# A change to a kernel

A Trainium2 kernel in Tile. Each change is traced through the code before it is run; then its result is given, and at the end why.

## The inputs

From the reference program:

~~~python
D_MODEL = 1024
BATCH = 1
SEQ = 512
DEPTH = 2
HEAD_DIM = 64
BLOCK = 128
A_HEADS = 8
A_KV_HEADS = 2
WINDOW = 128
B_HEADS = 8
FOX_BIAS_INIT = 3.0
C_HEADS = 8
IDX_HEADS = 4
IDX_DIM = 64
DSA_TOPK_MAX = 256
D_HEADS = 8
MLA_Q_RANK = 256
MLA_KV_RANK = 128
MLA_NOPE = 64
MLA_ROPE = 32
MLA_V = 64
ROPE_THETA = 10000.0
N_EXPERTS = 16
N_GROUPS = 4
EXPERTS_PER_GROUP = N_EXPERTS // N_GROUPS
TOPK_GROUPS = 1
TOPK_EXPERTS = 2
D_FF_EXPERT = 512
LN_EPS = 1e-5
RMS_EPS = 1e-6
ALPHA = (2 * DEPTH) ** 0.25
BETA = (8 * DEPTH) ** -0.25
N_EVEN = (DEPTH + 1) // 2
N_ODD = DEPTH // 2
MIX_WIDTH = A_HEADS * HEAD_DIM + B_HEADS * HEAD_DIM
EVEN_SIZES = (A_HEADS * HEAD_DIM, A_KV_HEADS * HEAD_DIM, A_KV_HEADS * HEAD_DIM,
              B_HEADS * HEAD_DIM, B_HEADS * HEAD_DIM, B_HEADS * HEAD_DIM, B_HEADS)
EVEN_VALUE_SLOTS = (2, 5)
ODD_VALUE_SLOTS = (2,)
kernel_name = 'hybrid_swa_fox_dsa_mla_grouped_moe_deepnorm'
_drawn_inputs = setup_inputs
def setup_inputs(seed: int = 0) -> dict:
    key = jax.random.key(seed)
    ks = jax.random.split(key, 20)
    nrm = lambda k, shape, scale: jax.random.normal(k, shape, jnp.float32) * scale
    even_in, odd_in = sum(EVEN_SIZES), sum(ODD_SIZES)
    ukv_scale = jnp.tile(jnp.concatenate([jnp.ones((MLA_NOPE,), jnp.float32),
                                          jnp.full((MLA_V,), BETA, jnp.float32)]), D_HEADS)
    return {
        'x': nrm(ks[0], (BATCH, SEQ, D_MODEL), 1.0),
        'even_w_in': nrm(ks[1], (N_EVEN, D_MODEL, even_in), D_MODEL ** -0.5) * _col_scale(EVEN_SIZES, EVEN_VALUE_SLOTS),
        'even_b_f': FOX_BIAS_INIT + nrm(ks[2], (N_EVEN, B_HEADS), 0.1),
        'even_sinks': nrm(ks[3], (N_EVEN, A_HEADS), 1.0),
        'odd_w_in': nrm(ks[4], (N_ODD, D_MODEL, odd_in), D_MODEL ** -0.5) * _col_scale(ODD_SIZES, ODD_VALUE_SLOTS),
        'odd_q_norm': 1.0 + nrm(ks[5], (N_ODD, MLA_Q_RANK), 0.02),
        'odd_kv_norm': 1.0 + nrm(ks[6], (N_ODD, MLA_KV_RANK), 0.02),
        'odd_w_uq': nrm(ks[7], (N_ODD, MLA_Q_RANK, D_HEADS * (MLA_NOPE + MLA_ROPE)), MLA_Q_RANK ** -0.5),
        'odd_w_ukv': nrm(ks[8], (N_ODD, MLA_KV_RANK, D_HEADS * (MLA_NOPE + MLA_V)), MLA_KV_RANK ** -0.5) * ukv_scale,
        'w_o': nrm(ks[9], (DEPTH, MIX_WIDTH, D_MODEL), MIX_WIDTH ** -0.5 * BETA),
        'ln_g': 1.0 + nrm(ks[10], (DEPTH, 2, D_MODEL), 0.02),
        'ln_b': nrm(ks[11], (DEPTH, 2, D_MODEL), 0.02),
        'router_w': nrm(ks[12], (D_MODEL, N_EXPERTS), D_MODEL ** -0.5),
        'router_b': nrm(ks[13], (N_EXPERTS,), 0.01),
        'moe_w_gate': nrm(ks[14], (DEPTH, N_EXPERTS, D_MODEL, D_FF_EXPERT), D_MODEL ** -0.5),
        'moe_w_up': nrm(ks[15], (DEPTH, N_EXPERTS, D_MODEL, D_FF_EXPERT), D_MODEL ** -0.5 * BETA),
        'moe_w_down': nrm(ks[16], (DEPTH, N_EXPERTS, D_FF_EXPERT, D_MODEL), D_FF_EXPERT ** -0.5 * BETA),
    }
def setup_inputs(seed=0):
    import zlib
    import numpy as np
    out = dict(_drawn_inputs(seed))
    spreads = {}
    factors = {'even_b_f': 56.952,
     'even_sinks': 5.367,
     'odd_q_norm': 8.0,
     'odd_kv_norm': 8.0,
     'odd_w_uq': 2.9}
    for name, (base, spread) in spreads.items():
        noise = np.random.default_rng([zlib.crc32(name.encode()), seed]).standard_normal(out[name].shape)
        drawn = base * np.exp(spread * noise) if base else spread * noise
        out[name] = jnp.asarray(drawn.astype(out[name].dtype))
    for name, factor in factors.items():
        out[name] = (out[name] * factor).astype(out[name].dtype)
    return out
~~~

## The kernel

This version passes the check below. Parts that the changes do not touch are left out, as marked.

~~~python
from contextlib import ExitStack, nullcontext
import numpy as np
import concourse.bass as bass
import concourse.tile as tile
from concourse import mybir
from concourse._compat import with_exitstack
F32 = mybir.dt.float32
F32R = mybir.dt.float32r
F16 = mybir.dt.float16
BF16 = mybir.dt.bfloat16
I32 = mybir.dt.int32
U32 = mybir.dt.uint32
AF = mybir.ActivationFunctionType
ALU = mybir.AluOpType
AX = mybir.AxisListType
PSUM = bass.MemoryType.PSUM
DRAM = bass.MemoryType.DRAM
D = 1024
S = 512
NT = 4
KD = 8
HD = 64
NE = 16
FF = 512
ALPHA = 4.0 ** 0.25
LN_EPS = 1e-5
RMS_EPS = 1e-6
NEG = -1.0e30
TAKEN = -3.0e38
CAP = 96
OOB = 2048.0
# ... lines 32 to 38 stand in the diff
WARM = 36
EVEN_ORDER = "a0 a1 a2 a3 o0 o1"
ODD_ORDER = "d0 q0 d1 q1 R0 d2 d3 r0 r1 t1 t2 t3 c0 c1 o0 o1 c2 c3"
ROUTE_ORDER = "y0 l0 y1 l1 y2 l2 y3 l3 r02 r23 r34"
TAIL_ORDER = ("p00 p10 p20 p30 / p01 c0 p11 c1 m0 m1 n02 p21 c2 p31 c3 e0 e1 m2 m3 n24 e2 e3",
              "p00 p10 / p20 p30 p01 c0 p11 c1 p21 c2 p31 c3 m0 m1 n04 e0 m2 e1 m3 e2 e3")
def rope_tables():
    half = 16
    inv = np.float32(10000.0) ** (-np.arange(half, dtype=np.float32) / np.float32(half))
    ang = np.arange(S, dtype=np.float32)[:, None] * inv[None, :].astype(np.float32)
    return np.ascontiguousarray(
        np.concatenate([np.cos(ang), np.sin(ang)], axis=1).astype(np.float32))
@with_exitstack
def trunk_kernel(ctx: ExitStack, tc, x_in, even_w_in, even_b_f, even_sinks, odd_w_in,
                 odd_q_norm, odd_kv_norm, odd_w_uq, odd_w_ukv, w_o, ln_g, ln_b, router_w,
                 router_b, moe_w_gate, moe_w_up, moe_w_down, rope_cs, out):
    nc = tc.nc
    V, A, G, T = nc.vector, nc.scalar, nc.gpsimd, nc.tensor
    const = ctx.enter_context(tc.tile_pool(name="const", bufs=1))
    dram = ctx.enter_context(tc.tile_pool(name="dram", bufs=1, space=DRAM))
    ps = ctx.enter_context(tc.tile_pool(name="ps", bufs=1, space=PSUM))
    hl = ctx.enter_context(tc.tile_pool(name="hl", bufs=4))
    wp = ctx.enter_context(tc.tile_pool(name="wp", bufs=3))
    sm = ctx.enter_context(tc.tile_pool(name="sm", bufs=2))
    xo = ctx.enter_context(tc.tile_pool(name="xo", bufs=1))
    class Rows:
        def __init__(self, tag, dt=F32R):
            self.t = [xo.tile([128, 4, S], dt, name=f"{tag}{j}", tag=f"{tag}{j}") for j in range(2)]
# ... lines 67 to 80 left out
    V.tensor_scalar(ident, jp, 0.0, None, op0=ALU.is_equal)
    tri = const.tile([128, 128], F32, name="tri")
    V.tensor_scalar(tri, jp, 0.0, None, op0=ALU.is_ge)
    tri16 = const.tile([128, 128], F16, name="tri16")
    V.tensor_scalar(tri16, jp, 0.0, None, op0=ALU.is_gt)
# ... lines 86 to 94 left out
    V.tensor_scalar(trib, jp, 0.0, NEG, op0=ALU.is_gt, op1=ALU.mult)
    idb = const.tile([128, 128], BF16, name="idb")
    V.tensor_scalar(idb, jp, 0.0, None, op0=ALU.is_equal)
# ... lines 98 to 100 left out
    V.tensor_tensor(out=wbias, in0=wbias, in1=ndist[:, 256:512], op=ALU.add)
# ... lines 102 to 124 left out
    in_order = [False]
    def first(ins):
        return tc.keep_in_program_order(ins) if in_order[0] else ins
    def wload(pieces, a, b, push=False):
        t = wp.tile([128, 2048], F32, name="wraw", tag="w")
        v = t[:, :a * b].rearrange("p (a b) -> p a b", a=a)
        for dst, src in pieces(v):
            with tc.issue_after(hold[0].ins) if hold[0] else nullcontext():
# ... lines 133 to 146 left out
    def ksplit(w, n, eng=V):
        rows = []
        for u in range(w.shape[1] // n):
            h, l = unit(w[:, u * n:(u + 1) * n, :], eng[u] if isinstance(eng, list) else eng)
            rows += [(h[:, j, :], l[:, j, :]) for j in range(n)]
        return rows
# ... lines 153 to 158 left out
        first(V.tensor_tensor(out=ldst, in0=src, in1=hdst.bitcast(F32), op=ALU.subtract))
    def rsqrt(var, eps, n, pin=lambda ins: ins):
# ... lines 161 to 163 left out
            c = new("rs_c")
            if n == 1:
                pin(V.scalar_tensor_tensor(out=c, in0=r, scalar=v, in1=r, op0=ALU.mult, op1=ALU.mult))
            else:
                pin(V.tensor_tensor(out=c, in0=r, in1=r, op=ALU.mult))
                pin(V.tensor_tensor(out=c, in0=c, in1=v, op=ALU.mult))
            return c
        v, h, q, p, r, o = new("rs_v"), new("rs_h"), new("rs_q", I32), new("rs_p"), new("rs_r"), new("rs_o", F32, 8)
        pin(V.tensor_scalar(v, var, eps, None, op0=ALU.add))
        pin(V.tensor_scalar(q, v.bitcast(I32), -0.5, float(0x5F3759DF), op0=ALU.mult, op1=ALU.add))
        pin(V.tensor_scalar(h, v, -0.5 * 0.375 ** 3, None, op0=ALU.mult))
        q = q.bitcast(F32)
        c = square(q, v)
        pin(V.scalar_tensor_tensor(out=p, in0=c, scalar=-10.0 / 3, in1=c, op0=ALU.add, op1=ALU.mult))
        pin(V.scalar_tensor_tensor(out=r, in0=p, scalar=5.0, in1=q, op0=ALU.add, op1=ALU.mult))
        c = square(r, h)
        pin(V.scalar_tensor_tensor(out=o, in0=c, scalar=1.5 * 0.375, in1=r, op0=ALU.add, op1=ALU.mult))
        return o
    def ln_stats(sts):
        n = len(sts)
        mv = sm.tile([128, n, 2], F32, name="mv", tag=f"mv{n}")
        for j, st in enumerate(sts):
            V.bn_aggr(mv[:, j, :], st)
        return mv, rsqrt(mv[:, :, 1], LN_EPS, n)
    def ln_apply(y, mu, rs, gb, bb):
        V.scalar_tensor_tensor(out=y, in0=y, scalar=mu, in1=gb, op0=ALU.subtract, op1=ALU.mult)
        V.scalar_tensor_tensor(out=y, in0=y, scalar=rs, in1=bb, op0=ALU.mult, op1=ALU.add)
    def minus(mu, rs):
# ... lines 192 to 200 stand in the diff
    def new_xr(j, nm="xr"):
        return xo.tile([128, 2, D], F32, name=f"{nm}{2 * j}", tag=f"xr{2 * j}")
    def new_x(j):
        t = new_xr(j)
        xr[2 * j:2 * j + 2] = [t[:, 0, :], t[:, 1, :]]
    for j in range(2):
        new_x(j)
    def transpose_x(i, XH, XL):
        for c in range(2):
            p = ps_t()
            for k in range(4):
                T.transpose(p[:, k * 128:(k + 1) * 128], xr[i][:, (c * 4 + k) * 128:(c * 4 + k + 1) * 128], ident)
            pv = p.rearrange("p (k t) -> p k t", k=4)
            split_to(XH.t[c][:, :, i * 128:(i + 1) * 128], XL.t[c][:, :, i * 128:(i + 1) * 128], pv)
    def proj_t(w, XH, XL, eng=V):
        h, l = unit(w, eng)
        o = ps_a()
        for k in range(KD):
            mm3(o, h[:, k, :], l[:, k, :], XH[k], XL[k], k == 0, k == KD - 1)
        return o
    def proj_n(rows, XH, XL, i, n, midway=None):
        o = ps_a()
        for k in range(KD):
            if k == KD // 2 and midway:
                midway()
            mm3(o[:, :n], XH[k][:, i * 128:(i + 1) * 128], XL[k][:, i * 128:(i + 1) * 128],
                rows[k][0], rows[k][1], k == 0, k == KD - 1)
        return o
    HALF = (slice(0, 64), slice(64, 128))
# ... lines 230 to 233 left out
    def stack_q(o, scales, dst):
        for h in range(2):
            a, b = HALF[h], HALF[1 - h]
            A.activation(out=dst[h][a], in_=o[a], func=AF.Copy, scale=scales[h])
# ... lines 238 to 253 left out
    def softmax(work, Sp, n, bias=None, slopes=None, sink=None, norm=V):
# ... lines 255 to 257 left out
        for h in range(2):
            if bias:
                V.tensor_tensor_reduce(out=pt[h], in0=Sp[h], in1=bias[h], scale=1.0,
# ... lines 261 to 272 left out
        for h in range(2):
            A.activation(out=pt[h], in_=(pt if bias else Sp)[h], func=AF.Exp,
                         bias=nm[:, h:h + 1], scale=(slopes[0][h] if slopes else 1.0), accum_out=sums[:, h:h + 1])
# ... lines 276 to 304 left out
    def router_fold(l):
# ... lines 306 to 314 left out
        V.tensor_reduce(out=sc, in_=p[:, 0:2 * KD * NE].rearrange("p (j k e) -> p j e k", j=2, k=KD), axis=AX.X, op=ALU.add)
        rwg = rwgb[:, 0]
        V.scalar_tensor_tensor(out=rwg, in0=sc[:, 0:1, :].to_broadcast([128, KD, NE]), scalar=-1.0 / D, in1=rwg,
                               op0=ALU.mult, op1=ALU.add)
        return rwg, sc[:, 1, :]
    def choose(t0, t1):
        n = t1 - t0
        ts_ = slice(t0, t1)
        sel = sm.tile([128, NT, NE], F32, name="sel", bufs=1)[:, 0:n]
        V.tensor_tensor(out=sel, in0=aff[:, ts_], in1=rb.unsqueeze(1).to_broadcast([128, n, NE]), op=ALU.add)
        sg = sel.rearrange("p t (g j) -> p (t g) j", j=4)
        pr = sm.tile([128, 16, 6], F32, name="pr", bufs=1)[:, 0:4 * n]
        V.tensor_tensor(out=pr[:, :, 0:2], in0=sg[:, :, 0:2], in1=sg[:, :, 2:4], op=ALU.add)
        V.tensor_tensor(out=pr[:, :, 2:4], in0=sg[:, :, 0:4:2], in1=sg[:, :, 1:4:2], op=ALU.add)
        V.tensor_tensor(out=pr[:, :, 4:5], in0=sg[:, :, 0:1], in1=sg[:, :, 3:4], op=ALU.add)
        V.tensor_tensor(out=pr[:, :, 5:6], in0=sg[:, :, 1:2], in1=sg[:, :, 2:3], op=ALU.add)
        gs = sm.tile([128, NT, 4], F32, name="gs")[:, 0:n]
        V.tensor_reduce(out=gs.rearrange("p t g -> p (t g)"), in_=pr, axis=AX.X, op=ALU.max)
        gm = sm.tile([128, NT], F32, name="gm")[:, 0:n]
        V.tensor_reduce(out=gm, in_=pr.rearrange("p (t g) c -> p t (g c)", t=n), axis=AX.X, op=ALU.max)
# ... lines 335 to 348 left out
        i8 = sm.tile([128, NT, 8], U32, name="ri8", bufs=1)
        for i in range(n):
            V.max(m8[:, i, :], sel[:, i, :])
        for i in range(n):
            V.max_index(i8[:, i, :], m8[:, i, :], sel[:, i, :])
        f8 = sm.tile([128, NT, 2], F32, name="rf8")[:, 0:n]
        V.tensor_copy(f8, i8[:, 0:n, 0:2])
        V.tensor_tensor(out=O[:, ts_].rearrange("p t c e -> p (t c) e"), in0=io16.unsqueeze(1).to_broadcast([128, 2 * n, NE]),
                        in1=f8.rearrange("p t c -> p (t c)").unsqueeze(2).to_broadcast([128, 2 * n, NE]), op=ALU.is_equal)
        V.tensor_tensor(out=M[:, ts_], in0=O[:, ts_, 0, :], in1=O[:, ts_, 1, :], op=ALU.add)
    def weights():
        t = sm.tile([128, NT, 2, NE], F32, name="gt", tag="gt", bufs=1)
        V.tensor_tensor(out=t, in0=O, in1=aff.unsqueeze(2).to_broadcast([128, NT, 2, NE]), op=ALU.mult)
        a2 = sm.tile([128, NT, 2], F32, name="a2")
        V.tensor_reduce(out=a2, in_=t, axis=AX.X, op=ALU.add)
        as_ = sm.tile([128, NT], F32, name="as_")
        V.tensor_tensor(out=as_, in0=a2[:, :, 0], in1=a2[:, :, 1], op=ALU.add)
        V.reciprocal(as_, as_)
        V.tensor_tensor(out=gates, in0=a2, in1=as_.unsqueeze(2).to_broadcast([128, NT, 2]), op=ALU.mult)
    def slots(sl, oh0, t0, t1):
        pp = ps_s()
        n = t1 - t0
        T.matmul(pp[:, 0:n * NE], tri16, M[:, t0:t1].rearrange("p t e -> p (t e)"), start=True, stop=(t1 == 1))
        for j in range(1, t1):
            a = max(t0, j)
            T.matmul(pp[:, (a - t0) * NE:n * NE], ones16, M[:, a - j:t1 - j].rearrange("p t e -> p (t e)"),
                     start=False, stop=(j == t1 - 1))
        V.scalar_tensor_tensor(out=sl[:, t0:t1], in0=pp[:, 0:n * NE].rearrange("p (t e) -> p t e", e=NE), scalar=1.0,
# ... lines 377 to 384 stand in the diff
                for i in range(t0, t1):
                    T.matmul(ps2[c][:, k * CAP:(k + 1) * CAP], xr[i][:, (c * 4 + k) * 128:(c * 4 + k + 1) * 128],
                             oh0[:, i, :], start=False, stop=(i == NT - 1 and k == 3))
    def after_slots(sl, oht, flag):
        Of = O.rearrange("p t c e -> p (t c) e")
        R = sm.tile([128, NT * 2, NE], F16, name="R", bufs=1)
        V.tensor_tensor(out=R, in0=Of, in1=recc.rearrange("p t c -> p (t c)").unsqueeze(2).to_broadcast([128, 8, NE]), op=ALU.mult)
        t = sm.tile([128, NT, 2, NE], F32, name="pt", tag="gt", bufs=1)
        V.tensor_tensor(out=t, in0=O, in1=sl.unsqueeze(2).to_broadcast([128, NT, 2, NE]), op=ALU.mult)
        pos = sm.tile([128, NT * 2], F32, name="pos")
        V.tensor_reduce(out=pos, in_=t.rearrange("p t c e -> p (t c) e"), axis=AX.X, op=ALU.add)
        sp = ps_s()
        for j in range(NT * 2):
            oh = sm.tile([128, CAP], F16, name="oh", bufs=4)
            V.tensor_scalar(oh, slot1, pos[:, j:j + 1], None, op0=ALU.is_equal)
            T.matmul(sp[:CAP, 0:NE], oh, R[:, j, :], start=(j == 0), stop=(j == NT * 2 - 1))
        V.tensor_scalar(idx[:CAP], sp[:CAP, 0:NE], OOB, None, op0=ALU.add)
        p = ps_t()
        for i in range(NT):
            eq = sm.tile([128, CAP], F32, name="eq")
            V.tensor_scalar(eq, slot1, sl[:, i, NE - 1:NE], None, op0=ALU.is_equal)
            T.transpose(p[:CAP, i * 128:(i + 1) * 128], eq, ident)
        A.copy(oht, p[:CAP, :])
        cnt = ps_t()
        for j in range(NT):
            T.matmul(cnt[:, 0:NE], ones16, M[:, j, :], start=(j == 0), stop=(j == NT - 1))
        V.tensor_reduce(out=flag, in_=cnt[:, 0:NE], axis=AX.X, op=ALU.max)
        weights()
        og = sm.tile([128, NT * 2, NE], F32, name="og", tag="gt", bufs=1)
        V.tensor_tensor(out=og, in0=O.rearrange("p t c e -> p (t c) e"),
                        in1=gates.rearrange("p t c -> p (t c)").unsqueeze(2).to_broadcast([128, 8, NE]), op=ALU.mult)
        sg = ps_t()
        for j in range(NT * 2):
            eq = sm.tile([128, CAP], F32, name="eq")
            V.tensor_scalar(eq, slot1, pos[:, j:j + 1], None, op0=ALU.is_equal)
            T.matmul(sg[:CAP, 0:NE], eq, og[:, j, :], start=(j == 0), stop=(j == NT * 2 - 1))
        A.activation(out=gslot[:CAP], in_=sg[:CAP, 0:NE], func=AF.Copy, scale=1.0 / ALPHA)
    def half_proj(chunk, oH, oL, g, i):
        o = ps_a()
        for k in range(4):
            ts_ = slice(i * 128, (i + 1) * 128)
            mm3(o, oH[4 * g + k][:, ts_], oL[4 * g + k][:, ts_], *chunk[k], k == 0, k == 3)
        return o
    def out_proj0(chunk_src, oH, oL, g, cs=range(2)):
        for c in cs:
            rows = ksplit(wload(chunk_src(c, g), 4, 512), 2, G)
            for i in range(NT):
                ys = xr[i][:, c * 512:(c + 1) * 512]
                V.scalar_tensor_tensor(out=ys, in0=ys, scalar=ALPHA, in1=half_proj(rows, oH, oL, g, i),
                                       op0=ALU.mult, op1=ALU.add)
    def out_proj(l, chunk_src, oH, oL, g, x1d, yd, work, main):
        lnt = wp.tile([128, 2, D], F32, name="lnt", tag="w")
        gb, bb = lnt[:, 0, :], lnt[:, 1, :]
        spread(gb, ln_g[l, 0])
        spread(bb, ln_b[l, 0])
        sts = [sm.tile([128, 2, 6], F32, name="st", tag="st", bufs=4) for _ in range(NT)]
        if main:
            rwg, rsc = router_fold(l)
            u = sm.tile([128, NT, NE], F32, name="u", bufs=1)
            lgs = ps_s()[:, 0:2 * NT * NE].rearrange("p (c t e) -> p c t e", c=2, t=NT)
            sl = sm.tile([128, NT, NE], F32, name="sl", bufs=1)
            work.tile([128, 2048], F32, name="wraw4", tag="v")
            work.tile([128, 4, CAP], F32R, name="hH", tag="hH")
            work.tile([128, 4, CAP], F32R, name="hL", tag="hL")
            work.tile([128, 152], F32, name="gap")
            oht = work.tile([CAP, S], F32R, name="oht")
            oh0 = work.tile([128, NT, CAP], F32, name="oh0")
        rows = [ksplit(wload(chunk_src(c, g), 4, 512), 2) for c in range(2)]
        def tile_y(i):
            for c in range(2):
                ys = xr[i][:, c * 512:(c + 1) * 512]
                V.tensor_tensor(out=ys, in0=ys, in1=half_proj(rows[c], oH, oL, g, i), op=ALU.add)
                V.bn_stats(sts[i][:, c, :], ys)
                if main:
                    p = ps_t()
                    for k in range(4):
                        T.transpose(p[:, k * 128:(k + 1) * 128], ys[:, k * 128:(k + 1) * 128], ident)
                    yT = work.tile([128, 512], F32, name="yT", tag="sg", bufs=2)
                    A.copy(yT, p)
                    for k in range(4):
                        T.matmul(lgs[:, c, i, :], yT[:, k * 128:(k + 1) * 128], rwg[:, c * 4 + k, :],
                                 start=(k == 0), stop=(k == 3))
        def tile_ln(i):
            mv, rs = ln_stats(sts[i:i + 1])
            if main:
# ... lines 470 to 477 stand in the diff
        if not main:
            for i in range(NT):
                tile_y(i)
                tile_ln(i)
            return
        ps2 = None
        for f, *n in ROUTE_ORDER.split():
            i = int(n[0])
            if f == "y":
                tile_y(i)
            elif f == "l":
                tile_ln(i)
            else:
                j = int(n[1])
# ... lines 492 to 500 stand in the diff
        with tc.tile_pool(name="ev", bufs=1) as ev, tc.tile_pool(name="evw", bufs=4) as work:
            XH = Rows("XH")
            XL = Rows("XL")
            sink = ev.tile([128, 8], F32, name="sink")
            bcast(sink, even_sinks[0])
            sinks = ev.tile([128, 8], F32, name="sinks")
            V.tensor_tensor(out=sinks, in0=sink, in1=islope, op=ALU.mult)
            bf = ev.tile([128, 8], F32, name="bf")
            bcast(bf, even_b_f[0])
            vt = ev.tile([128, NT, 640], F32, name="vt")
            z = ev.tile([128, NT, 8], F32, name="z")
            cc = ev.tile([128, NT, 8], F32, name="cc")
            az = ev.tile([128, 32], F32, name="az")
            lf = ev.tile([128, NT, 8], F32, name="lf")
            cts = ev.tile([32, 128], F32, name="cts")
            def q_tiles(j):
                return ev.tile([128, 4, S], F32R, name="qs", tag=f"qs{j}")
            def k_pair(j):
                return ev.tile([128, 2, 2, S], F32R, name="ks", tag=f"ks{j}")
            kb0 = [k_pair(1), k_pair(2)]
            qa0 = q_tiles(0)
            oA = ev.tile([128, 4, S], F32, name="oA")
            oB = ev.tile([128, 2, S], F32, name="oB")
            def cols(c0, n):
                return lambda v: [(v, w[:, :, c0:c0 + n])]
            def q_a(g, qs):
                W = wload(lambda v: [(v[:, :, 0:128], w[:, :, g * 128:g * 128 + 128]),
# ... lines 528 to 548 left out
            def values(n, trans=False):
                rows, W = [], []
                for kh in range(2):
                    ks = slice(kh * 4, kh * 4 + 4)
                    if n == 0:
                        W.append(wload(lambda v: [(v[:, :, 0:128], w[:, ks, 640:768]),
                                                  (v[:, :, 128:324], w[:, ks, 1792:1988])], 4, 324))
                    else:
                        W.append(wload(lambda v: [(v, w[:, ks, 1988:2312])], 4, 324))
# ... lines 558 to 560 left out
                if trans:
                    nc.sync.dma_start(rw, router_w.rearrange("(k p) e -> p k e", p=128))
                    in_order[0] = True
                    transpose_x(0, XH, XL)
                for kh in range(2):
                    rows += ksplit(W[kh], 2)
                in_order[0] = False
# ... lines 568 to 592 left out
            def forget():
                zf = z.rearrange("p a b -> p (a b)")
                A.activation(out=az, in_=zf, func=AF.Abs)
                A.activation(out=az, in_=az, func=AF.Exp, scale=-1.0)
                A.activation(out=az, in_=az, func=AF.Ln, bias=1.0)
# ... lines 598 to 660 left out
            def wo_src(c, g):
                cs = slice(c * 512, c * 512 + 512)
                if g == 0:
                    return lambda v: [(v[0:64], wo[0:256, cs].rearrange("(k p) c -> p k c", p=64)),
                                      (v[64:128], wo[256:512, cs].rearrange("(k p) c -> p k c", p=64))]
                return lambda v: [(v, wo[512:1024, cs].rearrange("(k p) c -> p k c", p=128))]
# ... lines 667 to 670 left out
            def split_tile(i, O):
                ts_ = slice(i * 128, (i + 1) * 128)
# ... lines 673 to 683 left out
    def odd_mixer(ahead=()):
        w = odd_w_in[0].rearrange("(k p) c -> p k c", p=128)
        wo = w_o[1]
        with tc.tile_pool(name="od", bufs=1, reuse_waits="tile") as od, tc.tile_pool(name="odw", bufs=4, reuse_waits="tile") as work:
# ... lines 688 to 704 left out
            def rope(dst, x, i, nh, scl, tg):
                cb = cst[:, i, 0:16].unsqueeze(1).to_broadcast([128, nh, 16])
                sb = cst[:, i, 16:32].unsqueeze(1).to_broadcast([128, nh, 16])
                x1, x2 = x[:, :, 0:16], x[:, :, 16:32]
                t = [work.tile([128, nh, 16], F32, name=f"rp{tg}{j}", tag=f"rp{tg}{j}", bufs=1) for j in range(4)]
                for j, (a_, b_) in enumerate(((x1, cb), (x2, sb), (x1, sb), (x2, cb))):
# ... lines 711 to 714 left out
            for kh in range(2):
                rows += ksplit(ahead.pop(0) if ahead else latent_load(kh), 2, G)
            latq = [hl.tile([128, 1024], F32R, name="latq", tag=t).rearrange("p (k t) -> p k t", k=2) for t in ("H", "L")]
            latk = [hl.tile([128, 1024], F32R, name="latk", tag=t)[:, 0:512] for t in ("H", "L")]
            for i in range(NT):
                o = proj_n(rows, XH, XL, i, 484)
                A.copy(vc[:, i, :], o[:, 0:64])
                A.activation(out=wi[:, i, :], in_=o[:, 64:68], func=AF.Copy, scale=0.5)
                sq = work.tile([128, S], F32, name="sq", tag="pT", bufs=3)
                ss = sm.tile([128, 2], F32, name="ss")
                A.activation(out=sq[:, 0:256], in_=o[:, 68:324], func=AF.Square, scale=256.0 ** -0.5, accum_out=ss[:, 0:1])
                A.activation(out=sq[:, 256:384], in_=o[:, 324:452], func=AF.Square, scale=128.0 ** -0.5, accum_out=ss[:, 1:2])
# ... lines 727 to 738 left out
                ts_ = slice(i * 128, (i + 1) * 128)
# ... lines 740 to 755 left out
            def index_scores(i):
                n = (i + 1) * 128
                s_ = score[i]
                for b in range(2):
# ... lines 760 to 762 left out
                    for h in range(2):
                        rl = work.tile([128, S], F32, name="rl", tag="p")
                        A.activation(out=rl[:, :n], in_=Sp[h], func=AF.Relu, scale=0.125)
# ... lines 766 to 769 left out
            rows = ksplit(wload(lambda v: [(v, odd_w_uq[0].rearrange("(k p) c -> p k c", p=128))], 2, 768), 1, G)
            def up_q(i):
                ts_ = slice(i * 128, (i + 1) * 128)
                for c in range(2):
                    cs = slice(c * 384, (c + 1) * 384)
                    o = ps_a()
                    for k in range(2):
                        mm3(o[:, :384], latq[0][:, k, ts_], latq[1][:, k, ts_], rows[k][0][:, cs], rows[k][1][:, cs],
# ... lines 778 to 780 left out
                    A.activation(out=qn[:, :, 0:64], in_=ov[:, :, 0:64], func=AF.Copy, scale=sc)
# ... lines 782 to 792 left out
            for b in range(4):
                o = ps_a()
                bs = slice(b * 128, (b + 1) * 128)
# ... lines 796 to 798 left out
            for i in range(NT):
                o = ps_a()
                ts_ = slice(i * 128, (i + 1) * 128)
# ... lines 802 to 820 left out
            def attn_d(b, dst):
                O = ps_o()
                for i in range(NT):
                    nb = i + 1
                    n = nb * 128
                    qs = slice(i * 128, (i + 1) * 128)
# ... lines 827 to 833 left out
            def attn_c(i):
# ... lines 835 to 839 left out
                    for h in range(2):
                        logits(Sp[h], qc[b // 2][:, 2 * (b % 2) + h, i * 128:(i + 1) * 128], kc[:, :, :n])
                    pt = softmax(work, Sp, n, [score[i] if i else wbias[:, 128:256]] * 2,
                                 ([2.0 ** -(2 * b + 1), 2.0 ** -(2 * b + 2)], nslope[:, 2 * b:2 * b + 2]))
                    pv(work, pt, nb, O, b * 128, lambda j, h: vc[:, j, :])
                ts_ = slice(i * 128, (i + 1) * 128)
                split_to(oH.t[0][:, :, ts_], oL.t[0][:, :, ts_], O.rearrange("p (b t) -> p b t", b=4))
            oR = od.tile([128, 2, S], F32, name="oR", tag="ki")
            def wo_src(c, g):
                return lambda v: [(v, wo[g * 512:(g + 1) * 512, c * 512:(c + 1) * 512].rearrange("(k p) c -> p k c", p=128))]
            oH = None
            for f, n in ODD_ORDER.split():
                n = int(n)
                if f == "d" and oH is None:
                    attn_d(n, lambda O: A.copy(oR[:, n, :], O))
                elif f == "d":
                    attn_d(n, lambda O: split_to(oH[4 + n], oL[4 + n], O))
                elif f == "q":
                    q_c(n)
                elif f == "R":
                    oH, oL = Rows("XH"), Rows("XL")
                elif f == "r":
                    split_to(oH[4 + n], oL[4 + n], oR[:, n, :])
                elif f == "t":
                    top_keys(n)
                    key_bias(n)
                elif f == "c":
                    attn_c(n)
# ... lines 868 to 874 stand in the diff
        ahead = {}
        eH, eL, lH, lL = ("XH0", "XL0", "XH1", "XL1") if l == 0 else ("XH1", "XL1", "XH0", "XL0")
        w_ = "w" * RING + "v"
        slot_of = "eE" + "ssswwl" + w_[2:] + "ppxp" + "01" + ("sss" + w_ + "ppp" + "01") * 3 + w_ * 16
        xg_of = {}
        def spare(nm):
            return mo.tile([128, 2048], F32, name=nm, tag="sp", bufs=3)
        def load(w, e, c):
            if (w, e, c) in ahead:
                return ahead.pop((w, e, c))
            k = nload[0]
            nload[0] += 1
            return fetch(slot_of[k], w, e, c)
        def fetch(t, w, e, c, chain=False):
            if t == "s":
                t = spare("wraw4")
            elif t == "v":
                t = mo.tile([128, 2048], F32, name="wraw4", tag="v")
            elif t == "p":
                t = wp.tile([128, 2048], F32, name="wraw", tag="w")
            elif t in "eElx":
                t = xo.tile([128, 2048], F32, name="wraw3", tag=dict(e=eH, E=eL, l=lL, x=lH)[t])
            elif t in "01":
                t = new_xr(int(t), "wraw5").rearrange("p a b -> p (a b)")
            else:
                t = mo.tile([128, 2048], F32, name="wraw2", tag="w2", bufs=RING)
            v = t.rearrange("p (a b) -> p a b", a=4)
            if w == "d":
# ... lines 903 to 905 left out
            with tc.issue_after(prev[0].ins) if chain and prev[0] else nullcontext():
                prev[0] = hold[0] = nc.sync.dma_start(v, src)
            return v
        def gather(e):
            if len(xgs) == 2 and nload[0] > len(AHEAD):
                m4 = xo.tile([128, 2, D], F32, name="m4", tag=lH)
                xgs.extend(m4[:CAP, j, :] for j in range(2))
            xg_of[e] = xgs.pop(0)
            G.indirect_dma_start(out=xg_of[e], out_offset=None, in_=x1d[:, :],
                                 in_offset=bass.IndirectOffsetOnAxis(ap=idx[:CAP, e:e + 1], axis=0),
                                 bounds_check=S - 1, oob_is_err=False)
        def rows_in(e):
            xg = xg_of.pop(e)
            xgs.append(xg)
            for c in range(2):
# ... lines 921 to 924 left out
                put_rows(c, p)
        def put_rows(c, p):
            split_to(gH[:, c * 4:c * 4 + 4, :].rearrange("p k t -> p (k t)"),
                     gL[:, c * 4:c * 4 + 4, :].rearrange("p k t -> p (k t)"), p[:, 0:4 * CAP])
        def up(w, e, first=None, n=1):
            os_ = [ps_s()[:CAP, 0:FF // n] for _ in range(n)]
            for c in range(2):
                rows = first[c] if first else ksplit(load(w, e, c), 2, low_of(w, e, c))
                for j, o in enumerate(os_):
                    cs = slice(j * FF // n, (j + 1) * FF // n)
                    for k in range(4):
                        mm3(o, gH[:, c * 4 + k, :], gL[:, c * 4 + k, :], rows[k][0][:, cs], rows[k][1][:, cs],
                            c == 0 and k == 0, c == 1 and k == 3)
            return os_
        def act(g, u, n=1):
            sg = mo.tile([128, FF], F32, name="sg", tag="sg", bufs=2)[:CAP]
            A.activation(out=sg, in_=g[0], func=AF.Silu)
            for j in range(n):
                cs = slice(j * FF // n, (j + 1) * FF // n)
                V.tensor_tensor(out=sg[:, cs], in0=sg[:, cs], in1=u[j], op=ALU.mult)
            return sg
        def hidden(sg, n=1):
            hH = mo.tile([128, 4, CAP], F32R, name="hH", tag="hH")
            hL = mo.tile([128, 4, CAP], F32R, name="hL", tag="hL")
            for j in range(n):
                p = ps_t()
                ks = slice(j * 4 // n, (j + 1) * 4 // n)
                for k in range(ks.start, ks.stop):
                    T.transpose(p[:, k * CAP:(k + 1) * CAP], sg[:, k * 128:(k + 1) * 128], ident[:CAP, :CAP])
                split_to(hH[:, ks].rearrange("p k t -> p (k t)"), hL[:, ks].rearrange("p k t -> p (k t)"),
                         p[:, ks.start * CAP:ks.stop * CAP])
            return hH, hL
        def down_load(e):
            return [load("d", e, c) for c in range(2)]
        def low_of(w, e, c):
            return [G if 2 * c + u in LOW_ON_POOL.get((w, e), ()) else V for u in range(2)]
        def down(e, raw, hH, hL):
            for c in range(2):
                cs = slice(c * 512, (c + 1) * 512)
                rows = ksplit(raw[c], 2, low_of("d", e, c))
                o = ps_a()
                for k in range(4):
                    mm3(o[:CAP], hH[:, k, :], hL[:, k, :], rows[k][0], rows[k][1], k == 0, k == 3)
                yield c, cs, o
        def scatter(e, hH, hL):
            raw = down_load(e)
            if not yos:
                m3 = xo.tile([128, 2, D], F32, name="m3", tag=lL)
                yos.extend(m3[:CAP, j, :] for j in range(2))
            for c, cs, o in down(e, raw, hH, hL):
                A.activation(out=yos[e % 2][:, cs], in_=o[:CAP], func=AF.Copy, scale=gslot[:CAP, e:e + 1])
            G.indirect_dma_start(out=yd[:, :], out_offset=bass.IndirectOffsetOnAxis(ap=idx[:CAP, e:e + 1], axis=0),
                                 in_=yos[e % 2], in_offset=None, bounds_check=S - 1, oob_is_err=False, compute_op=ALU.add)
        queue = list(range(3, NE))
        sg = h = None
        order = [(w, e, c) for e in range(4) for w in "gud" for c in range(2)]
        order.sort(key=lambda x: (3 * (x[1] + (x[0] == "d")) + "gud".index(x[0])))
# ... lines 982 to 999 stand in the diff
                scatter(e - 1, *h)
            n = 2 if e == last else 1
            u = up("u", e, None, n)
            sg = act(g, u, n)
            if e < last:
                rows_in(e + 1)
                while xgs and len(queue):
                    gather(queue.pop(0))
                if h:
                    scatter(e - 1, *h)
        raw = down_load(last)
        lnt = spare("lnt").rearrange("p (c d) -> p c d", c=2)
        gb, bb = lnt[:, 0, :], lnt[:, 1, :]
        spread(gb, ln_g[l, 1])
        spread(bb, ln_b[l, 1])
        following()
        for i in range(NT):
            if i % 2 == 0:
                new_x(i // 2)
            with tc.issue_after(hold[0].ins):
                hold[0] = nc.sync.dma_start(xr[i], yd[i * 128:(i + 1) * 128, :])
        gl = gslot[:CAP, last:last + 1]
        sq = spare("sq")[:, 0:D]
        ls = sm.tile([128, NT, 8], F32, name="ls", bufs=1)
        rs_of = {}
        def keep(ins):
            return tc.keep_in_program_order(ins)
        def part(i, c):
            cs = slice(c * 512, (c + 1) * 512)
            q = ps_s()
            for j in range(2):
                T.matmul(q, oht[:, i * 128:(i + 1) * 128], m2[:CAP, j, cs], start=(j == 0), stop=(j == 1))
            keep(V.tensor_tensor_reduce(out=xr[i][:, cs], in0=q, in1=xr[i][:, cs], scale=1.0,
                                        scalar=(ls[:, i, 0:1] if c else 0.0), op0=ALU.add, op1=ALU.add,
                                        accum_out=ls[:, i, c:c + 1]))
        def centre(i):
            keep(V.tensor_scalar(ls[:, i, 2:3], ls[:, i, 1:2], -1.0 / (D * 32), None, op0=ALU.mult))
            keep(V.tensor_scalar(ls[:, i, 3:4], ls[:, i, 1:2], -1.0 / D, None, op0=ALU.mult))
            A.activation(out=sq, in_=xr[i], func=AF.Square, bias=ls[:, i, 2:3], scale=1.0 / 32, accum_out=ls[:, i, 4:5])
        def scales(i, j):
            rs = rsqrt(ls[:, i:j, 4], LN_EPS / ALPHA ** 2, j - i, keep)
            rs_of.update((k, rs[:, k - i:k - i + 1]) for k in range(i, j))
        def times(i):
            n = LN2_POOL
            if n:
                G.tensor_scalar(xr[i][:, 0:n], xr[i][:, 0:n], ls[:, i, 3:4], 1.0, op0=ALU.add, op1=ALU.mult)
                G.tensor_tensor(out=xr[i][:, 0:n], in0=xr[i][:, 0:n], in1=gb[:, 0:n], op=ALU.mult)
            keep(V.scalar_tensor_tensor(out=xr[i][:, n:], in0=xr[i][:, n:], scalar=ls[:, i, 3:4], in1=gb[:, n:],
                                        op0=ALU.add, op1=ALU.mult))
        def end(i):
            cs, vs = slice(0, D - LN2_DVE), slice(D - LN2_DVE, D)
            if cs.stop:
                A.activation(out=xr[i][:, cs], in_=xr[i][:, cs], func=AF.Copy, scale=rs_of[i])
                G.tensor_tensor(out=xr[i][:, cs], in0=xr[i][:, cs], in1=bb[:, cs], op=ALU.add)
            keep(V.scalar_tensor_tensor(out=xr[i][:, vs], in0=xr[i][:, vs], scalar=rs_of[i], in1=bb[:, vs],
                                        op0=ALU.mult, op1=ALU.add))
            finish(i)
        h = hidden(sg, 2)
        for steps, (c, cs, o) in zip(TAIL_ORDER[l].split("/"), down(last, raw, *h)):
            A.activation(out=m2[:CAP, 0, cs], in_=o[:CAP], func=AF.Copy, scale=gl)
            V.scalar_tensor_tensor(out=m2[:CAP, 1, cs], in0=o[:CAP], scalar=gl, in1=m2[:CAP, 0, cs].bitcast(F32),
# ... lines 1061 to 1063 left out
    def dense_moe(l, finish):
        with tc.tile_pool(name="de", bufs=1) as de:
# ... lines 1066 to 1068 left out
            for i in range(NT):
                for c in range(2):
                    p = ps_t()
                    for k in range(4):
                        T.transpose(p[:, k * 128:(k + 1) * 128],
                                    xr[i][:, (c * 4 + k) * 128:(c * 4 + k + 1) * 128], ident)
# ... lines 1075 to 1079 left out
                A.activation(out=xr[i], in_=xr[i], func=AF.Copy, scale=ALPHA)
# ... lines 1081 to 1092 left out
            with tc.For_i(0, NE, 1) as e:
                wg = de.tile([128, KD, FF], F32, name="dwg")
                wu = de.tile([128, KD, FF], F32, name="dwu")
                wd = de.tile([128, 4, D], F32, name="dwd")
# ... lines 1097 to 1103 left out
                for m in range(4):
                    ms = slice(m * 128, (m + 1) * 128)
# ... lines 1106 to 1110 left out
                    V.tensor_tensor(out=hT[:, m, :], in0=hT[:, m, :], in1=ou, op=ALU.mult)
                for i in range(NT):
                    for c in range(2):
                        cs = slice(c * 512, (c + 1) * 512)
                        o = ps_a()
                        for m in range(4):
                            T.matmul(o, hT[:, m, i * 128:(i + 1) * 128], wd[:, m, cs], start=(m == 0), stop=(m == 3))
                        V.scalar_tensor_tensor(out=xr[i][:, cs], in0=o, scalar=ge[:, i:i + 1], in1=xr[i][:, cs],
                                               op0=ALU.mult, op1=ALU.add)
            gb = de.tile([128, D], F32, name="dlng")
            bb = de.tile([128, D], F32, name="dlnb")
            spread(gb, ln_g[l, 1])
            spread(bb, ln_b[l, 1])
            for i in range(NT):
                st = sm.tile([128, 2, 6], F32, name="st", tag="st", bufs=4)
                for c in range(2):
                    V.bn_stats(st[:, c, :], xr[i][:, c * 512:(c + 1) * 512])
                mv, rs = ln_stats([st])
                ln_apply(xr[i], mv[:, 0, 0:1], rs, gb, bb)
                finish(i)
    def write_out(i):
        nc.sync.dma_start(out[0, i * 128:(i + 1) * 128, :], xr[i])
    flags = const.tile([128, 2], F32, name="flags")
    def x_load(i):
        nc.sync.dma_start(xr[i], x_in[0, i * 128:(i + 1) * 128, :])
    x1d0 = dram.tile([S, D], F32, name="x1d0")
    x1d1 = dram.tile([S, D], F32, name="x1d1")
    yd0 = dram.tile([S, D], F32, name="yd0")
# ... lines 1139 to 1146 stand in the diff
    most = const.tile([128, 1], I32, name="most")
    V.tensor_reduce(out=flags[:, 0:1], in_=flags, axis=AX.X, op=ALU.max)
    V.tensor_copy(most, flags[:, 0:1])
    full = nc.values_load(most[0:1, 0:1], min_val=0, max_val=S)
    hold[0] = None
    with tc.If(full > CAP):
        for i in range(NT):
            nc.sync.dma_start(xr[i], x1d0[i * 128:(i + 1) * 128, :])
        dense_moe(0, lambda i: None)
        out_proj(1, *odd_mixer(), x1d1, None, None, False)
        dense_moe(1, write_out)
_INS = ['x', 'even_w_in', 'even_b_f', 'even_sinks', 'odd_w_in', 'odd_q_norm', 'odd_kv_norm', 'odd_w_uq',
        'odd_w_ukv', 'w_o', 'ln_g', 'ln_b', 'router_w', 'router_b', 'moe_w_gate', 'moe_w_up', 'moe_w_down']
_OUTS = [((1, 512, 1024), 'float32')]
def kernel(**inputs):
    import concourse.bacc as _bacc
    from concourse.bass_utils import run_bass_kernel_spmd as _run
    nc = _bacc.Bacc("TRN2", target_bir_lowering=False, num_devices=1)
    arrays, args = {}, []
    given = {name: np.ascontiguousarray(inputs[name]) for name in _INS}
    given["rope"] = rope_tables()
    for name, a in given.items():
        arrays[f"in_{name}_dram"] = a
        args.append(nc.dram_tensor(f"in_{name}_dram", a.shape, mybir.dt.from_np(a.dtype), kind="ExternalInput").ap())
    for i, (shape, dtype) in enumerate(_OUTS):
        dt = mybir.dt.from_np(np.dtype(dtype))
        args.append(nc.dram_tensor(f"out_{i}_dram", shape, dt, kind="ExternalOutput").ap())
    with tile.TileContext(nc) as tc:
# ... lines 1175 to 1178 left out
~~~

## The check

Each version is built for the chip and then run in the instruction-level simulator with its race detector on. The run must end, and the outputs must be finite and agree with the reference within bounds. A version can fail by a data race, a semaphore race, a deadlock, NaN or inf, wrong values, a read of memory that it has not written, or a refusal by the build. The simulator fills memory that was never written with NaN and refuses most reads of bytes that still belong to an earlier tile. Tile gives a tile its slot at its first write; tiles of one tag take their slots in the order in which the code first writes them, while other ready work may be reordered; a deadlock over slots is found when the kernel is built.

## Change 1, to the kernel above

~~~diff
--- before.py
+++ after.py
@@ -32,7 +32,7 @@
 PS_A, PS_S, PS_T, PS_O = 2, 3, 2, 1
 RING = 5
 AHEAD = (2, 3, 4, 0, 1, 5, 6, 8, 9, 10, 12, 13, 7, 14, 11, 15)
-LN1_DVE = (0, 0, 0, 256)
+LN1_DVE = (0, 0, 0, 1024)
 LN2_DVE = 768
 LN2_POOL = 256
 LOW_ON_POOL = {("d", 14): (3,), ("d", 15): (2,)}
@@ -192,9 +192,11 @@
         nm = sm.tile([128, 1], F32, name="nmr", bufs=4)
         V.scalar_tensor_tensor(out=nm, in0=mu, scalar=-1.0, in1=rs, op0=ALU.mult, op1=ALU.mult)
         return nm
-    def affine(x, gb, bb, nv):
+    def affine(x, gb, bb, nv, half=None):
         for e, cs in ((G, slice(0, D - nv)), (V, slice(D - nv, D))):
-            if cs.start < cs.stop:
+            if half is not None:
+                cs = slice(half * 512, half * 512 + 512)
+            if cs.start < cs.stop and (half is None or e is V):
                 e.tensor_tensor(out=x[:, cs], in0=x[:, cs], in1=gb[:, cs], op=ALU.mult)
                 e.tensor_tensor(out=x[:, cs], in0=x[:, cs], in1=bb[:, cs], op=ALU.add)
     xr = [None] * NT
@@ -377,8 +379,8 @@
                                in1=M[:, t0:t1], op0=ALU.add, op1=ALU.mult)
         return V.tensor_tensor(out=oh0[:, t0:t1], in0=slot1.unsqueeze(1).to_broadcast([128, n, CAP]),
                                in1=sl[:, t0:t1, 0:1].to_broadcast([128, n, CAP]), op=ALU.is_equal)
-    def first_rows(ps2, oh0, t0, t1):
-        for c in range(2):
+    def first_rows(ps2, oh0, t0, t1, cs=range(2)):
+        for c in cs:
             if t0 == 0:
                 T.matmul(ps2[c][:, 0:4 * CAP], idb, cm[:, 0:2 * CAP].bitcast(BF16), start=True, stop=False)
             for k in range(4):
@@ -470,8 +472,12 @@
                 V.scalar_tensor_tensor(out=u[:, i, :], in0=lgs[:, 0, i, :], scalar=rs, in1=rsc, op0=ALU.mult, op1=ALU.add)
                 V.scalar_tensor_tensor(out=u[:, i, :], in0=lgs[:, 1, i, :], scalar=rs, in1=u[:, i, :], op0=ALU.mult, op1=ALU.add)
                 A.activation(out=aff[:, i, :], in_=u[:, i, :], func=AF.Sigmoid)
-            A.activation(out=xr[i], in_=xr[i], func=AF.Identity, scale=rs, bias=minus(mv[:, 0, 0:1], rs))
-            affine(xr[i], gb, bb, LN1_DVE[i])
+            tc.keep_in_program_order(A.activation(out=xr[i], in_=xr[i], func=AF.Identity, scale=rs, bias=minus(mv[:, 0, 0:1], rs)))
+            if i < NT - 1 or not main:
+                x1(i, True)
+        def x1(i, whole=False):
+            if whole:
+                affine(xr[i], gb, bb, LN1_DVE[i])
             nc.gpsimd.dma_start(x1d[i * 128:(i + 1) * 128, :], xr[i])
             if main:
                 nc.gpsimd.dma_start(yd[i * 128:(i + 1) * 128, :], xr[i])
@@ -492,9 +498,17 @@
                 if i == 0:
                     ps2 = [ps_o(), ps_s()]
                 choose(i, j)
-                slots(sl, oh0, i, j)
-                first_rows(ps2, oh0, i, j)
-        return sl, ps2, oht
+                if j < NT:
+                    slots(sl, oh0, i, j)
+                    first_rows(ps2, oh0, i, j)
+                    continue
+                affine(xr[i], gb, bb, D, 0)
+                oh = slots(sl, oh0, i, j)
+                first_rows(ps2, oh0, i, j, (0,))
+                affine(xr[i], gb, bb, D, 1)
+                first_rows(ps2, oh0, i, j, (1,))
+                x1(i)
+        return sl, ps2, oht, oh
     def even_mixer():
         w = even_w_in[0].rearrange("(k p) c -> p k c", p=128)
         wo = w_o[0]
@@ -868,7 +882,7 @@
                 elif f == "o":
                     out_proj0(wo_src, oH, oL, 1, (n,))
             return wo_src, oH, oL, 0
-    def moe(l, mo, sl, ps2, oht, x1d, yd, flag, following, finish):
+    def moe(l, mo, sl, ps2, oht, oh, x1d, yd, flag, following, finish):
         last = NE - 1
         nload = [0]
         prev = [None]
@@ -982,18 +996,23 @@
         for k in AHEAD:
             ahead[order[k]] = fetch(slot_of[k], *order[k], True)
         nload[0] = len(AHEAD)
-        g0 = [ksplit(load("g", 0, c), 2) for c in range(2)]
         m1 = xo.tile([128, 2, D], F32, name="m1", tag=eH)
         m2 = xo.tile([128, 2, D], F32R, name="m2", tag=eL)
         xgs, yos = [m1[:CAP, j, :] for j in range(2)], []
         gH, gL = (m2[:, j, 0:KD * CAP].rearrange("p (k t) -> p k t", k=KD) for j in range(2))
-        for c in range(2):
-            put_rows(c, ps2[c])
-        after_slots(sl, oht, flag)
-        for e in (1, 2):
-            gather(e)
+        with tc.issue_after(oh.ins):
+            in_order[0] = True
+            g0 = [ksplit(load("g", 0, 0), 2)]
+            for c in range(2):
+                put_rows(c, ps2[c])
+            g0.append(ksplit(load("g", 0, 1), 2))
+            in_order[0] = False
         for e in range(NE):
             g = up("g", e, None if e else g0)
+            if e == 0:
+                after_slots(sl, oht, flag)
+                for i in (1, 2):
+                    gather(i)
             if sg:
                 h = hidden(sg)
             if e == last:
@@ -1139,8 +1158,8 @@
     yd1 = dram.tile([S, D], F32, name="yd1")
     def layer(l, proj, x1d, yd, following, finish):
         with tc.tile_pool(name="mo", bufs=1, reuse_waits="tile") as mo:
-            sl, ps2, oht = out_proj(l, *proj, x1d, yd, mo, True)
-            moe(l, mo, sl, ps2, oht, x1d, yd, flags[:, l:l + 1], following, finish)
+            sl, ps2, oht, oh = out_proj(l, *proj, x1d, yd, mo, True)
+            moe(l, mo, sl, ps2, oht, oh, x1d, yd, flags[:, l:l + 1], following, finish)
     early = []
     layer(0, even_mixer(), x1d0, yd0, lambda: early.extend(latent_load(kh, True) for kh in range(2)), lambda i: None)
     layer(1, odd_mixer(early), x1d1, yd1, lambda: None, write_out)
~~~

### Trace

1. Hunks in order.
 - `LN1_DVE` entry 3 goes from 256 to 1024.
 - `affine` gains `half`, touching columns of `xr[i]`.
 - `first_rows` gains `cs`, touching banks `ps2[c]`.
 - `tile_ln` keeps its Identity activation in program order and moves the affine and the stores to a new `x1`.
 - The route loop handles `r34` by halves and returns `oh`, the instruction that writes `oh0`.
 - `moe` takes `oh`. It puts g0's split and `put_rows` under `issue_after` with `in_order[0] = True`, and splits the second g0 piece after `put_rows`. These use `xo` tags eH and eL, and `hl` units.
 - `after_slots` and the gathers of experts 1 and 2 move behind `up("g", 0)`.
 - `layer` passes `oh` along.

2. `affine` with `half`. For `affine(xr[3], gb, bb, D, 0)`, nv = 1024. The G slice is 0:0, then `cs` is overwritten to 0:512, and `half is None or e is V` is false for G, so G is skipped. V runs on 0:512. With half = 1, V runs on 512:1024. Without `half`, nv = 1024 gives G an empty slice and V all 1024 columns, while nv = 0 gives G everything. All are SBUF operands on VectorE or GpSimd. Every column is scaled exactly once.

3. Is any tile's affine or store lost? ROUTE_ORDER runs l0, l1, l2 with `i < NT - 1`, so `x1(i, True)` does the affine and both stores. l3 with main does only the activation. Then `r34` has i = 3, j = 4 and skips the `j < NT` branch. It does half 0, `slots`, `first_rows` on c = 0, half 1, `first_rows` on c = 1, and `x1(3)` with whole False, which stores x1d and yd. In the non-main path every i goes through `x1(i, True)`. `x1` is bound before any call of `tile_ln`. Nothing is lost or doubled.

4. PSUM accumulation in `first_rows`. r02 opens c = 0 and 1 with `start=True`. r23 adds tile 2. r34 adds tile 3, with `stop` at k = 3 in each bank. Bank c = 0 needs columns 0:512 of `xr[3]`, written by half 0 before it in the code. Bank c = 1 needs half 1, likewise earlier. The two groups sit in different tiles (`ps_o`, `ps_s`), so neither `start` clears the other's bits, which agrees with the Trainium skill's page "PSUM — Partial Sum Buffer" on the zero region being one bank. Correct as written.

5. Is `oh` defined and of the right kind? `slots` returns the `V.tensor_tensor` that writes `oh0`. The r34 branch always runs last, so `oh` is bound at the return. `oh.ins` follows the form of `hold[0].ins`. The local `oh` in `after_slots` is another scope.

6. `after_slots` behind `up("g", 0)`. The `ps_s` tiles from there are g, sp, u, with PS_S = 3 slots. g stays live until `act`; sp ends with the write of `idx`; u takes the third slot. `lgs`, `ps2[1]` and the `pp` tiles have their last readers earlier. `gather(1)` and `gather(2)` follow the write of `idx`. `nload[0]` is 16, not above `len(AHEAD)` = 16, so the `m4` branch stays off; both halves of `m1` are popped. `rows_in(1)` comes after. No stall arises from this move.

7. Now the reordered block. Which slots do the raw g0 weights live in? `order` sorted by key begins (g,0,0) key 0, (g,0,1) key 0, (u,0,0) key 1. So `order[0]` = (g,0,0) and `order[1]` = (g,0,1). AHEAD contains 0 and 1, with `fetch(slot_of[k], *order[k], True)`. `slot_of = "eE" + ...` gives 'e' for k = 0 and 'E' for k = 1. In `fetch`, `tag=dict(e=eH, E=eL, ...)[t]` puts raw (g,0,0) under tag eH and raw (g,0,1) under tag eL. For l = 0 these are XH0 and XL0; for l = 1, XH1 and XL1. The pool is `xo` with `bufs=1`, one slot per tag.

8. Who takes those slots next? `m1 = xo.tile(..., tag=eH)` and `m2 = xo.tile(..., tag=eL)`. `gH, gL` are views of `m2[:, j, ...]`, so the first write of `m2` is in `put_rows(0, ps2[0])`: `split_to(gH..., gL..., ...)`. That write needs the eL slot, so it needs the release of raw (g,0,1), and a release depends on all accessors of the tile. The accessors are its DMA and its split.

9. Before the change, `g0 = [ksplit(load("g", 0, c), 2) for c in range(2)]` stood ahead of `put_rows`, so both raw tiles were read before `m2` was first written. After it the code is `ksplit(load("g", 0, 0), 2)`, `put_rows` for c = 0 and 1, then `g0.append(ksplit(load("g", 0, 1), 2))`. `load` pops the fetched view from `ahead`, so no other copy is made; the read is of the eL tile itself.

10. Can the scheduler simply run the second split early? Only if nothing ties it behind `put_rows`. The block sets `in_order[0] = True`, and `first` turns into `tc.keep_in_program_order`. The printed last line of `split_to` is `first(V.tensor_tensor(out=ldst, in0=src, ...))`, with ldst = gL, which lies in `m2`. `ksplit` with its default `eng=V` goes through `unit`, whose body is among the omitted lines. The earlier user, `values`, raises `in_order` around both `transpose_x` and `ksplit`, which serves a purpose only if both kinds of split are kept. On that basis the V queue is fixed as: split (g,0,0), put_rows 0, put_rows 1, split (g,0,1).

11. The cycle follows. `put_rows` waits for the eL slot; the slot waits for the release of raw (g,0,1); the release waits for its split on V; that split is ordered after `put_rows` on V. Nothing outside can break it: `xo` has one buffer per tag, and nothing else reads that raw tile. It is the same in layer 0 and layer 1, and layer 0 meets it first.

12. Remaining places. `issue_after(oh.ins)` only adds edges from later V instructions to the earlier write of `oh0`, with no loop of its own. The `hl` units of g0 need the four out_proj units released after y3, which precedes the block. The kept Identity activation follows program order on ScalarE; it also runs in the `tc.If` path, and no printed line shows a fault there.

13. Weighing: the arithmetic, PSUM flags and stores hold. The slot cycle on tag eL does not depend on timing and is met while scheduling layer 0, before any value exists. The one reservation is the unseen body of `unit`: if its writes were not kept, the second split could slip ahead. The forecast is a deadlock over slots, found at the build.

Verdict before the run: it deadlocks (chance of passing: 7 in 100).

### Result

The version deadlocked.

~~~text
DeadlockException: Deadlock detected!
Tile wraw4_3400 (needed by I-3401, InstDMACopy from kernel.py::921) is waiting for a slot of tag 'sp' of pool 'mo' (bufs=3); all of that tag's slots are held by wraw4_2794, wraw4_2796, wraw4_2798.
Tile m2_2827 (needed by I-2836, InstTensorCopy from kernel.py::158) is waiting for a slot of tag 'XL0' of pool 'xo' (bufs=1); all of that tag's slots are held by wraw3_2802.
Tile oh_2892 (needed by I-2893, InstTensorScalarPtr from kernel.py::401) is waiting for a slot of tag 'oh' (without tag= or offset=, a tile's tag is its name) of pool 'sm' (bufs=4); all of that tag's slots are held by oh_2880, oh_2883, oh_2886, oh_2889.
Tile wraw2_3466 (needed by I-3467, InstDMACopy from kernel.py::921) is waiting for a slot of tag 'w2' of pool 'mo' (bufs=5); all of that tag's slots are held by wraw2_2804, wraw2_2806, wraw2_2808, wraw2_2810, wraw2_2812.
Tile wraw4_3634 (needed by I-3635, InstDMACopy from kernel.py::921) is waiting for a slot of tag 'v' of pool 'mo' (bufs=1); all of that tag's slots are held by wraw4_2822.
Tile wraw_3636 (needed by I-3637, InstDMACopy from kernel.py::921) is waiting for a slot of tag 'w' of pool 'wp' (bufs=3); all of that tag's slots are held by wraw_2814, wraw_2816, wraw_2824.
Tile wraw50_3740 (needed by I-3741, InstDMACopy from kernel.py::921) is waiting for a slot of tag 'xr0' of pool 'xo' (bufs=1); all of that tag's slots are held by wraw50_3346.
Tile wraw52_3762 (needed by I-3763, InstDMACopy from kernel.py::921) is waiting for a slot of tag 'xr2' of pool 'xo' (bufs=1); all of that tag's slots are held by wraw52_3368.
If the tiles on a line above must be live at the same time, raise bufs= for their tag or give some of them another tag.
  line 1193, in kernel: with tile.TileContext(nc) as tc:
~~~

## Trying a fix

Step 11 found the cycle: `m2_2827` waits at I-2836, line 158, for tag `XL0`, `bufs=1`, held by `wraw3_2802`, the raw (g,0,1). `m2` must inherit a slot read before `put_rows`; exchanging the tags of `m1` and `m2` supplies this and keeps the new order.

~~~diff
--- before.py
+++ after.py
@@ -997,6 +997,6 @@
             ahead[order[k]] = fetch(slot_of[k], *order[k], True)
         nload[0] = len(AHEAD)
-        m1 = xo.tile([128, 2, D], F32, name="m1", tag=eH)
-        m2 = xo.tile([128, 2, D], F32R, name="m2", tag=eL)
+        m1 = xo.tile([128, 2, D], F32, name="m1", tag=eL)
+        m2 = xo.tile([128, 2, D], F32R, name="m2", tag=eH)
         xgs, yos = [m1[:CAP, j, :] for j in range(2)], []
         gH, gL = (m2[:, j, 0:KD * CAP].rearrange("p (k t) -> p k t", k=KD) for j in range(2))
~~~

`m2` now follows raw (g,0,0), whose split precedes `put_rows`. `m1` follows raw (g,0,1) and is first written by `gather(1)`, after both splits. Both tiles hold 2048 four-byte elements per partition, so no space is added, and both layers are covered. The next mixer takes both tags only after the tail. Left-out lines or a fault hidden behind this deadlock, such as one in the moved `after_slots`, remain the risk; success is likely. Chance of passing: 85 in 100.

The patched version passed the check.

The run confirms that exchanging the tags cures the fault, with the split order and both `in_order[0]` lines kept; the patched version was not run on a chip. No ordering edge is written in. What it gives up is that the gathers into `m1` now wait for the split of (g, 0, 1) instead of (g, 0, 0).

## Why change 1 failed

With one buffer to a tag, the last reader of the earlier tile must not be ordered behind the first write of the next. The rule comes from the code and the message.

Before the change both splits stood ahead of `put_rows`, so program order agreed with the order that the slot needs. The other waits in the message are likely work backed up behind this one.

On a chip. The build stops while the instructions are being ordered, so no program exists and nothing reaches a chip.

The trace in hindsight. The forecast was right, and steps 7 to 11 decided it.

Step 10 rested on the left-out body of `unit` and inferred from `values` that its splits are kept. The deadlock bears this out: a free split would likely have been scheduled ahead of `put_rows`. The patched version does not test it further, since there the kept order and the slots agree.

Step 12's readings of `issue_after` and the kept activation as harmless are borne out for the simulator, since both stand in the patched version. Step 11's claim that layer 1 would meet the same cycle was not run.

To carry over. When a change moves the last use of a tile, or the first write of a later tile that must take over its slot, check whether anything orders that use behind that write. A pin to program order is one such order; with `bufs=1` the later tile is the next one of the tag, and with more buffers it is the one for which no slot is left.
